# A change to a kernel

A Trainium2 kernel in raw Bass. Each change is traced through the code before it is run; then its result is given, and at the end why.

## The inputs

From the reference program:

~~~python
D_MODEL = 1024
BATCH = 1
SEQ = 256
DEPTH = 2
CHUNK = 64
Q_BLOCK = 128
EPS = 1e-6
MASK_VALUE = -1e30
TINY = 1e-30
H_A = 4
DK_A = D_MODEL // 16
DV_A = 2 * DK_A
ROT_DIM = DK_A // 4
ROPE_THETA = 500000.0
H_B = 4
DK_B = D_MODEL // 16
DV_B = D_MODEL // 16
C_WIDTH = D_MODEL // 4
CONV_WIDTH = 3
D_MIX = H_A * DV_A + H_B * DV_B + C_WIDTH
SPLIT_SIZES = (H_A * 2 * DK_A, H_A * 2 * DK_A, H_A * DV_A,
               H_B * DK_B, H_B * DK_B, H_B * DV_B, H_B * DV_B,
               C_WIDTH, C_WIDTH, C_WIDTH)
D_IN = H_A * (4 * DK_A + DV_A) + H_B * (2 * DK_B + 2 * DV_B) + 3 * C_WIDTH
N_GROUPS = 4
EXPERTS_PER_GROUP = 8
N_EXPERTS = N_GROUPS * EXPERTS_PER_GROUP
TOP_K_INNER = 2
D_EXPERT = D_MODEL // 2
MOE_BLOCK = 256
kernel_name = "hymba_style_hybrid_diffattn_hgrn2_shortconv_hmoe"
_drawn_inputs = setup_inputs
def setup_inputs(seed: int = 0) -> dict:
    key = jax.random.key(seed)
    ks = jax.random.split(key, 24)
    f32 = jnp.float32
    def nrm(k, shape, scale):
        return jax.random.normal(k, shape, f32) * scale
    def gain(k, shape):
        return 1.0 + 0.02 * jax.random.normal(k, shape, f32)
    x = jax.random.normal(ks[0], (BATCH, SEQ, D_MODEL), f32)
    offsets = jax.random.randint(ks[1], (BATCH, 1), 0, 64, dtype=jnp.int32) * CHUNK
    positions = (offsets + jnp.arange(SEQ, dtype=jnp.int32)[None, :]).astype(jnp.int32)
    return {
        "x": x,
        "positions": positions,
        "norm_mix_g": gain(ks[2], (DEPTH, D_MODEL)),
        "w_in": nrm(ks[3], (DEPTH, D_MODEL, D_IN), D_MODEL ** -0.5),
        "attn_q_norm_g": gain(ks[4], (DEPTH, DK_A)),
        "attn_k_norm_g": gain(ks[5], (DEPTH, DK_A)),
        "lambda_q1": nrm(ks[6], (DEPTH, DK_A), 0.1),
        "lambda_k1": nrm(ks[7], (DEPTH, DK_A), 0.1),
        "lambda_q2": nrm(ks[8], (DEPTH, DK_A), 0.1),
        "lambda_k2": nrm(ks[9], (DEPTH, DK_A), 0.1),
        "attn_subln_g": gain(ks[10], (DEPTH, DV_A)),
        "hgrn_lower_bounds": nrm(ks[11], (DEPTH, H_B * DK_B), 0.5),
        "hgrn_norm_g": gain(ks[12], (DEPTH, DV_B)),
        "conv_w": nrm(ks[13], (DEPTH, CONV_WIDTH, C_WIDTH), CONV_WIDTH ** -0.5),
        "w_out": nrm(ks[14], (DEPTH, D_MIX, D_MODEL), D_MIX ** -0.5),
        "norm_ffn_g": gain(ks[15], (DEPTH, D_MODEL)),
        "router_group_w": nrm(ks[16], (DEPTH, D_MODEL, N_GROUPS), D_MODEL ** -0.5),
        "router_group_b": nrm(ks[17], (DEPTH, N_GROUPS), 0.01),
        "router_expert_w": nrm(ks[18], (DEPTH, D_MODEL, N_EXPERTS), D_MODEL ** -0.5),
        "router_expert_b": nrm(ks[19], (DEPTH, N_EXPERTS), 0.01),
        "expert_w_gate": nrm(ks[20], (DEPTH, N_EXPERTS, D_MODEL, D_EXPERT), D_MODEL ** -0.5),
        "expert_w_up": nrm(ks[21], (DEPTH, N_EXPERTS, D_MODEL, D_EXPERT), D_MODEL ** -0.5),
        "expert_w_down": nrm(ks[22], (DEPTH, N_EXPERTS, D_EXPERT, D_MODEL), D_EXPERT ** -0.5),
    }
def setup_inputs(seed=0):
    import zlib
    import numpy as np
    out = dict(_drawn_inputs(seed))
    spreads = {}
    factors = {'attn_k_norm_g': 2.931,
     'hgrn_lower_bounds': 2.819,
     'hgrn_norm_g': 4.457,
     'router_group_b': 14.993,
     'router_expert_b': 10.726,
     'lambda_q2': 3.245,
     'attn_subln_g': 3.07,
     'norm_ffn_g': 3.719}
    for name, (base, spread) in spreads.items():
        noise = np.random.default_rng([zlib.crc32(name.encode()), seed]).standard_normal(out[name].shape)
        drawn = base * np.exp(spread * noise) if base else spread * noise
        out[name] = __import__('jax').numpy.asarray(drawn.astype(out[name].dtype))
    for name, factor in factors.items():
        out[name] = (out[name] * factor).astype(out[name].dtype)
    return out
~~~

## The kernel

This version passes the check below. Parts that the changes do not touch are left out, as marked.

~~~python
import math
from contextlib import ExitStack
import numpy as np
import concourse.bass as bass
from concourse import mybir
F32 = mybir.dt.float32
I32 = mybir.dt.int32
U32 = mybir.dt.uint32
ALU = mybir.AluOpType
ACT = mybir.ActivationFunctionType
AX = mybir.AxisListType.X
ds = bass.ds
P = 128
# ... lines 14 to 23 left out
    def __init__(self, sem, per, credit=0):
        self.sem, self.per, self.credit = sem, per, credit
    def after(self, turn, n):
        return turn * self.per + (n + self.credit)
class Chain:
    def __init__(self, signal, turn):
        self.own, self.turn, self.sem, self.n = signal, turn, signal.sem, 0
# ... lines 31 to 37 left out
def hybrid_trunk(nc, a, out):
    DEPTH, D = a["norm_mix_g"].shape
    SEQ = a["x"].shape[1]
    D_IN = a["w_in"].shape[2]
    TI = SEQ // P
    KT = D // P
# ... lines 44 to 59 left out
    CAP = 32
    UG = 4
# ... lines 62 to 71 left out
    with ctx:
        def sb(name, shape, dt=F32):
            return ctx.enter_context(nc.sbuf_tensor(name, shape, dt))
        def sig(name, per, credit=0):
            return Signal(ctx.enter_context(nc.semaphore(name)), per, credit)
# ... lines 77 to 81 left out
        ident = sb("ident", [P, P])
        before = sb("before", [P, P])
# ... lines 84 to 128 left out
        ye = u[:, 4:6, :].rearrange("p a n -> p (a n)")
        ye_last = u[:, 10, 0:2 * P]
# ... lines 131 to 133 left out
        gatT = u[:, 7, TI * P:2 * TI * P]
        gtmp_first = u[:, 8, 0:TI * P].rearrange("p (i c) -> p i c", i=TI)
        spread, spreadT = gtmp, u[:, 7, 0:TI * P]
        gat_both = u[:, 7, :]
        sil, silr, actv = ([u[:, b, n * P:n * P + P] for b in (8, 12)] for n in range(3))
        actT = [u[:, b, 3 * P:4 * P] for b in (8, 12)]
# ... lines 140 to 155 left out
        over = rt2[:, 128:128 + NE * (SEQ // CAP - 1)].rearrange("p (n m) -> p n m", n=NE)
# ... lines 157 to 172 left out
        thr_cap = col(144, SEQ // CAP - 1)
        thr_grp = col(152, MAXX // UG)
# ... lines 175 to 190 left out
        psum = ctx.enter_context(nc.psum_tensor("psum", [P, 8, 512], F32))
        bank = [psum[:, i, :] for i in range(8)]
# ... lines 193 to 214 left out
        PLACES = FIRST + SECOND + LATER * (GROUPS - 3) + LAST[0:UG - 1] + [LAST[UG - 1][0:1]]
# ... lines 216 to 218 left out
        def placed(l, slots):
            return tuple(place(l, s) for s in slots)
# ... lines 221 to 226 left out
        def down_tiles(s):
            if s == ASIDE:
                early = hT[:, :, :].rearrange("p (j k) t -> p j (k t)", j=2)
                return [early[:, j, :] for j in range(2)] + [x[:, j, :] for j in range(2)]
# ... lines 231 to 238 left out
        pos_in, rows_in, out_done = sig("pos_in", 0), sig("rows_in", 0), sig("out_done", 0)
# ... lines 240 to 244 left out
        ring_full = [sig(f"ring_full{s}", 16 * loads(s, NE - 1))
                     for s in range(R + 7)]
        masks_again = sig("masks_again", MASKS)
        up_half = [sig(f"up_half{n}", 16) for n in range(2)]
# ... lines 249 to 256 stand in the diff
        rstd_ok, row_ps, row_sb = sig("rstd_ok", 1), sig("row_ps", 1), sig("row_sb", 1)
        proj_ps, cols_sb, proj_sb = sig("proj_ps", 13), sig("cols_sb", 2), sig("proj_sb", 11)
        hg_dve, hg_act, hg_qk = sig("hg_dve", 2), sig("hg_act", 3), sig("hg_qk", 1)
        z_diff, z_exp, z_ok = sig("z_diff", 8), sig("z_exp", 8), sig("z_ok", 8)
# ... lines 261 to 277 left out
        class Experts:
            def __init__(self, t, full):
# ... lines 280 to 282 left out
                self.gat_ps, self.gat_sb = sig(t + "gat_ps", 1), sig(t + "gat_sb", 1)
                self.gu_ps, self.gu_exp, self.act_ok = sig(t + "gu_ps", 4, 2), sig(t + "gu_exp", 4), sig(t + "act_ok", 4)
                self.ye_ps, self.ye_act, self.ye_dve = sig(t + "ye_ps", 4, 2), sig(t + "ye_act", 4), sig(t + "ye_dve", 4)
                self.scat_ps = sig(t + "scat_ps", 4)
# ... lines 287 to 291 left out
        IN_TURN = [(part, i) for i in range(UG) for part in ("up", "down")]
        OVERLAPPED = [("up", 0), ("up", 1), ("down", 0), ("up", 2), ("down", 1), ("up", 3), ("down", 2), ("down", 3)]
        LAST_TURN = [("up", 0), ("up", 1), ("down", 0), ("up", 2), ("down", 1), ("down", 2)]
        GU_BANK = (4, 6)
        SUM_BANK = (0, 1, 2, 3)
# ... lines 297 to 299 left out
        def extra_groups(e, l):
            e.wait_ge(routed.sem, routed.after(l, 1))
            settle(e)
            count = e.value_load(xinfo[0:1, l:l + 1, 0:1], min_val=0, max_val=MAXX // UG)
            prior = e.value_load(xinfo[0:1, l:l + 1, 1:2], min_val=0, max_val=DEPTH * MAXX // UG)
            return count, prior
        def projected(name):
            return PROJECTED.index(name) + 1
        def evicted(name):
            return [n for n in PROJECTED if n not in BY_COLUMNS].index(name) + 1
        def stream_ready(e, l, i):
# ... lines 311 to 317 stand in the diff
        def by_feature(name):
            return a[name].rearrange("l (p k) -> p l k", k=KT)
        @block.sync
        def _(e):
# ... lines 322 to 327 left out
            def first_section(l):
# ... lines 329 to 332 left out
                for n in range(4):
                    part = slice(2 * n, 2 * n + 2)
# ... lines 335 to 347 left out
            for n, name in enumerate(("lambda_q1", "lambda_k1", "lambda_q2", "lambda_k2")):
                e.dma_start(lamv[:, n, :, :], rows(name)).then_inc(params_in.sem, 16)
            for n, name in enumerate(("attn_q_norm_g", "attn_k_norm_g")):
                e.dma_start(qkg[:, n, :, :], rows(name)).then_inc(params_in.sem, 16)
            e.dma_start(subg[:, :, :], rows("attn_subln_g")).then_inc(params_in.sem, 16)
            e.dma_start(hng[:, :, :], rows("hgrn_norm_g")).then_inc(params_in.sem, 16)
# ... lines 354 to 360 left out
            for l in range(DEPTH):
# ... lines 362 to 369 left out
                def half_down(dst, s, ex, half):
                    src = a["expert_w_down"][l:l + 1, ds(ex, 1)].rearrange("l e (p j) n -> p (l e j) n", p=P)
                    e.dma_start(dst, src[:, 2 * half:2 * half + 2, :]).then_inc(ring_full[s].sem, 16)
                def unit(full, S, turn, i, ex, at=LATER, back=2):
# ... lines 374 to 377 left out
                    e.wait_ge(S.ye_ps.sem, S.ye_ps.after(turn, i + 1 - back))
                    part(full, sd, ex, 2)
                first = l * GROUPS
                if l:
# ... lines 382 to 384 left out
                    e.wait_ge(main.ye_ps.sem, main.ye_ps.after(first, -2))
# ... lines 386 to 389 left out
                if l:
                    e.wait_ge(main.ye_ps.sem, main.ye_ps.after(first, -1))
# ... lines 392 to 402 left out
                for n, name in enumerate(("cb", "bi1")):
# ... lines 404 to 425 left out
                e.wait_ge(op_ps.sem, op_ps.after(l, 4))
                part(ring_full, place(l, FIRST[2][0]), 2, 0)
                part(ring_full, place(l, FIRST[2][1]), 2, 1)
# ... lines 429 to 434 stand in the diff
                e.wait_ge(gate_read.sem, gate_read.after(l, 1))
                part(ring_full, gate_slot, 4, four.index(gate_slot))
                e.wait_ge(gate_read.sem, gate_read.after(l, 2))
                part(ring_full, place(l, FIRST[1][0]), 4, 1 - four.index(gate_slot))
                e.wait_ge(main.ye_ps.sem, main.ye_ps.after(first, 1))
# ... lines 440 to 444 left out
                e.wait_ge(main.ye_ps.sem, main.ye_ps.after(first, 3))
# ... lines 446 to 452 left out
                e.wait_ge(main.ye_ps.sem, main.ye_ps.after(first + 1, 1))
                part(ring_full, seven[2], 7, 2)
                with e.Fori(2, GROUPS - 1) as g:
                    for i in range(UG):
                        unit(ring_full, main, l * GROUPS + g, i, g * UG + i)
                count, prior = extra_groups(e, l)
                with e.If(count > 0):
                    with e.Fori(0, count) as t:
                        e.wait_ge(main.scat_ps.sem, main.scat_ps.after(l * GROUPS + GROUPS - 1, 0))
                        for i in range(UG):
                            ex = e.value_load(xinfo[0:1, l:l + 1, ds(t * UG + (2 + i), 1)], min_val=0, max_val=NE - 1)
                            unit(xring_full, extra, prior + t, i, ex)
                        e.wait_ge(extra.scat_ps.sem, extra.scat_ps.after(prior + t, 4))
                        settle(e)
                last = l * GROUPS + GROUPS - 1
                for i in range(UG - 1):
                    unit(ring_full, main, last, i, (GROUPS - 1) * UG + i, LAST, 3)
                sg, su, sd = placed(l, LAST[UG - 1])
                e.wait_ge(main.gu_ps.sem, main.gu_ps.after(last, UG - 3))
                part(ring_full, sg, NE - 1, 0)
                w_up = a["expert_w_up"][l:l + 1, NE - 1:NE].rearrange("l e (p k) n -> p (l e k n)", k=KT)
                for half in range(2):
                    c = slice(half * SLOT // 2, half * SLOT // 2 + SLOT // 2)
                    e.dma_start(slot(su)[:, c], w_up[:, c]).then_inc(up_half[half].sem, 16)
                e.wait_ge(main.ye_ps.sem, main.ye_ps.after(last, UG - 3))
                w_down = a["expert_w_down"][l:l + 1, NE - 1:NE].rearrange("l e (p j) n -> p (l e j n)", p=P)
                for half in range(2):
# ... lines 480 to 488 stand in the diff
                e.wait_ge(cols_sb.sem, cols_sb.after(l, 1))
                nc.gpsimd.memset(sT, 0.0).then_inc(cleared.sem, 1)
                nc.gpsimd.memset(restart, 1.0).then_inc(restart_ok.sem, 1)
# ... lines 492 to 528 left out
            def level_masks(e, c):
# ... lines 530 to 533 left out
                for n, B in enumerate(LEVELS[1:], 1):
                    nc.gpsimd.memset(second_blocks(n, B), 1.0).then_inc(c.step(), 1)
                e.wait_ge(c.sem, c.last())
                for n, B in enumerate(LEVELS[1:], 1):
# ... lines 538 to 541 left out
                for n, B in enumerate(LEVELS[1:], 1):
# ... lines 543 to 546 left out
            nc.gpsimd.memset(ident[:, :], 0.0).then_inc(made.step(), 1)
# ... lines 548 to 555 left out
            nc.gpsimd.affine_select(out=ident[:, :], in_=ident[:, :], compare_op=ALU.not_equal, fill=1.0,
# ... lines 557 to 561 left out
            nc.gpsimd.iota(thr_cap, [[CAP, SEQ // CAP - 1]], base=CAP, channel_multiplier=0, allow_small_or_imprecise_dtypes=True).then_inc(made.step(), 1)
            nc.gpsimd.iota(thr_grp, [[UG, MAXX // UG]], base=0, channel_multiplier=0, allow_small_or_imprecise_dtypes=True).then_inc(made.step(), 1)
# ... lines 564 to 581 left out
        def _(e):
            T = nc.tensor
            for S in (main, extra):
                e.sem_inc(S.gu_ps.sem, 2)
                e.sem_inc(S.ye_ps.sem, 2)
            e.wait_ge(const_ok.sem, ONES_MADE)
# ... lines 588 to 593 stand in the diff
                        last = T.transpose(bank[2 * i + half][:, k * P:k * P + P], rows[:, 4 * half + k, :], ident[:, :])
                    last.then_inc(ht_ps.sem, 1)
            def gate_transposes(S, turn, spread_too=False):
                e.wait_ge(S.gat_ok.sem, S.gat_ok.after(turn, 1))
                if spread_too:
                    for i in range(TI):
                        T.transpose(bank[7][:, i * P:i * P + P], spread[:, i, :], ident[:, :])
                for i in range(TI):
                    last = T.transpose(bank[7][:, (TI + i) * P:(TI + i) * P + P], gat[:, i, :], ident[:, :])
                last.then_inc(S.gat_ps.sem, 1)
            def gathered(S, turn):
                e.wait_ge(S.sel_ok.sem, S.sel_ok.after(turn, 1))
                for half in range(2):
                    for k in range(4):
                        for i in range(TI):
                            last = T.matmul(bank[GU_BANK[half]][:, k * P:k * P + P], h[:, i, 4 * half + k, :], sel[:, i, :],
                                            start=(i == 0), stop=(i == TI - 1))
                    last.then_inc(S.gath_ps.sem, 1)
            def last_experts(l, turn, slots, loaded):
# ... lines 613 to 619 stand in the diff
                def half_up(part, ks):
                    for k in ks:
                        for j in range(4):
                            last = T.matmul(bank[LAST_GU[part]][CAP * j:CAP * j + CAP, 0:P],
# ... lines 624 to 660 stand in the diff
                    expert_units(S, turn, order[0:2], slots, loaded, True)
                    gate_transposes(S, turn)
                    expert_units(S, turn, order[2:], slots, loaded, True)
                else:
                    gate_transposes(S, turn)
                    expert_units(S, turn, order, slots, loaded)
                e.wait_ge(S.gat_sb.sem, S.gat_sb.after(turn, 1))
                e.wait_ge(S.ye_act.sem, S.ye_act.after(turn, 4))
                e.wait_ge(S.ye_dve.sem, S.ye_dve.after(turn, 4))
# ... lines 670 to 676 stand in the diff
                    if part == "up":
                        e.wait_ge(S.full[sg].sem, loaded(sg, i))
                        e.wait_ge(S.full[su].sem, loaded(su, i))
                        if first_group and i < 2:
                            halves = [[slot(s)[:, k * 512:k * 512 + 512] for k in range(KT)] if s != IN_ROWS else up_rows for s in (sg, su)]
                            for part in range(2):
                                for k in range(KT):
                                    if i == 0 and part == 0 and k % 4 == 0:
                                        e.wait_ge(S.xg_ok.sem, S.xg_ok.after(turn, 1 + k // 4))
                                    for j in range(4):
                                        last = T.matmul(bank[GU_BANK[i]][CAP * j:CAP * j + CAP, P * part:P * part + P],
                                                        xg[:, k, CAP * i:CAP * i + CAP], halves[part][k][:, P * j:P * j + P],
                                                        start=(k == 0), stop=(k == KT - 1))
                                last.then_inc(S.gu_ps.sem if part else gate_read.sem, 1)
                            continue
                        gate_up = ring[:, sg:su + 1:su - sg, :].rearrange("p a (k n) -> p a k n", k=KT)
                        for k in range(KT):
                            if i == 0 and k % 4 == 0:
                                e.wait_ge(S.xg_ok.sem, S.xg_ok.after(turn, 1 + k // 4))
                            for j in range(4):
                                last = T.matmul(bank[GU_BANK[i % 2]][CAP * j:CAP * j + CAP, 0:2 * P], xg[:, k, CAP * i:CAP * i + CAP],
                                                gate_up[:, :, k, P * j:P * j + P], start=(k == 0), stop=(k == KT - 1))
                        last.then_inc(S.gu_ps.sem, 1)
                        continue
                    e.wait_ge(S.act_ok.sem, S.act_ok.after(turn, i + 1))
                    if i:
                        e.wait_ge(S.ye_act.sem, S.ye_act.after(turn, i))
                        e.wait_ge(S.ye_dve.sem, S.ye_dve.after(turn, i))
                    e.wait_ge(S.full[sd].sem, loaded(sd, i))
                    if sd == ASIDE:
                        e.wait_ge(S.full[IN_HT].sem, loaded(IN_HT, i))
                    down = down_tiles(sd)
                    for j in range(4):
                        for q in range(4):
                            last = T.matmul(bank[5][CAP * q:CAP * q + CAP, 0:2 * P], actT[i % 2][:, CAP * j:CAP * j + CAP],
                                            down[j][:, 2 * P * q:2 * P * q + 2 * P], start=(j == 0), stop=(j == 3))
                    last.then_inc(S.ye_ps.sem, 1)
            for l in range(DEPTH):
                stream_ready(e, l, 0)
# ... lines 716 to 721 left out
                def project_rows(W, name):
                    i = int(name[2])
                    for k in range(KT):
                        last = T.matmul(bank[PROJ_BANK[name]][:, :], hT[:, k, i * P:i * P + P], W[:, k, :],
                                        start=(k == 0), stop=(k == KT - 1))
                    last.then_inc(proj_ps.sem, 1)
                def project_columns(W, name, pair):
                    for c in range(2):
                        for k in range(KT):
                            c0 = pair * 256 + c * P
                            last = T.matmul(bank[PROJ_BANK[name]][:, c * SEQ:c * SEQ + SEQ], W[:, k, c0:c0 + P], hT[:, k, :],
# ... lines 733 to 738 left out
                def level(n):
# ... lines 740 to 745 left out
                    for pair in range(HP):
                        for i in range(1 if n == 8 else TI):
                            c, o = pair * SEQ + i * P, (pair * TI + i) * P
                            if n not in (0, 8):
                                last = T.matmul(bank[LEVEL_BANK[n]][:, o:o + P], left[:, c:c + P],
                                                apart[n % 2][:, pair * TI + i, :, :], start=True, stop=True)
                                continue
                            for hh in range(2):
# ... lines 754 to 756 left out
                                last = T.matmul(bank[ENDS_BANKS[n // 8][hh]][:, o:o + P], left[64 * hh:64 * hh + 64, c:c + P],
                                                right[64 * hh:64 * hh + 64, cr:cr + P], start=True, stop=True)
                    last.then_inc(lev_ps.sem, 1)
                def qk_transposes(i):
                    e.wait_ge(qk_ok.sem, qk_ok.after(l, i + 1))
                    for j in range(2):
                        for hd in range(HA):
                            last = T.transpose(bank[QKT_BANKS[i][j]][:, hd * P:hd * P + P], qk[:, j, i, hd * P:hd * P + P], ident[:, :])
                        last.then_inc(qkt_ps.sem, 1)
                def scores(i):
                    e.wait_ge(qkt_sb.sem, qkt_sb.after(l, 2 * i + 2))
                    n = (i + 1) * P
                    for hd in range(HA):
                        for c in range(2):
                            at, o = (c, hd * n) if i == 0 else (2 * c + hd // 2, hd % 2 * n)
                            last = T.matmul(bank[SCORE_BANKS[i][at]][:, o:o + n], qkT[64 * c:64 * c + 64, hd, i * P:i * P + P],
                                            qkT[64 * c:64 * c + 64, HA + hd, 0:n], start=True, stop=True)
                    last.then_inc(sc_ps.sem, 1)
                def weight_transposes(n, pairs):
                    for at, (hd, c) in enumerate(pairs):
                        last = T.transpose(bank[WT_BANK[n]][:, at * P:at * P + P], att_w[:, hd, c * P:c * P + P], ident[:, :])
# ... lines 778 to 819 left out
                if l == 0:
                    e.wait_ge(rows_in.sem, 32)
                    T.transpose(bank[0][:, 0:DEPTH * 8], prow, ident[0:DEPTH * 8, 0:DEPTH * 8]).then_inc(pro_pe.sem, 1)
# ... lines 823 to 883 left out
                for i in range(TI):
                    for hd in range(HB):
                        pair, hh, o = hd // 2, hd % 2, (i * HB + hd) * DB
                        last = T.matmul(bank[OB_BANK][:, o:o + DB], sT[:, hh, pair * TI + i, :],
                                        bib[:, i, hd * DB:hd * DB + DB], start=True, stop=(i == 0))
                        if i:
                            last = T.matmul(bank[OB_BANK][:, o:o + DB], far[:, hh, pair, :],
# ... lines 891 to 899 left out
                for i in range(TI):
                    for c in range(2):
                        last = T.transpose(bank[OBT_BANK][:, (c * TI + i) * P:(c * TI + i) * P + P],
                                           ob[:, i * 256 + c * P:i * 256 + c * P + P], ident[:, :])
# ... lines 904 to 906 left out
                project_out(0, (4, 5), final=True)
                oa_transposes(1)
                project_out(1, (4, 5))
                def router_logits(i):
                    if i == 0:
                        e.wait_ge(router_in.sem, 16 * (1 + 4 * DEPTH))
                    for k in range(KT):
                        if k % 4 == 0:
                            e.wait_ge(ht_sb.sem, ht_sb.after(l, 5 + 2 * i + k // 4))
                        last = T.matmul(bank[4][:, i * 64:i * 64 + NE + NG], hT[:, k, i * P:i * P + P], wr[:, l, k, :],
# ... lines 917 to 921 left out
                    transposed_rows(i, x[:, i, :].rearrange("p (c k) -> p k c", k=KT))
                stream_rows(0)
                e.wait_ge(oat_sb.sem, oat_sb.after(l, 2))
                project_out(1, (0, 1, 2, 3), final=True)
# ... lines 926 to 942 stand in the diff
                def turn_loaded(g):
                    return lambda s, i: ring_full[s].after(l, 16 * (loads(place(l, s), 2 * UG - 1) + i // 2 - 3)) + g * 32
                e.wait_ge(h_ok.sem, h_ok.after(l, 2))
                experts(main, l * GROUPS, OVERLAPPED, first, unit_loaded(0))
# ... lines 947 to 950 left out
                with e.If(count > 0):
                    with e.Fori(0, count) as t:
                        e.wait_ge(main.scat_ps.sem, main.scat_ps.after(l * GROUPS + GROUPS - 1, 0))
                        experts(extra, prior + t, IN_TURN, later, lambda s, i: xring_full[s].after(prior + t, 16 * (i // 2 + 1)))
                last_experts(l, l * GROUPS + GROUPS - 1, final, unit_loaded(GROUPS - 1))
        @block.scalar
        def _(e):
            A = nc.scalar.activation
            def experts(S, turn, order):
                ahead = 2 if order is OVERLAPPED else 0
                expert_units(S, turn, order[0:ahead])
                e.wait_ge(S.gat_ps.sem, S.gat_ps.after(turn, 1))
                A(gatT, bank[7][:, TI * P:2 * TI * P], ACT.Copy).then_inc(S.gat_sb.sem, 1)
                expert_units(S, turn, order[ahead:])
            def last_experts(l, turn):
                S, i = main, UG - 1
                e.wait_ge(S.gat_ps.sem, S.gat_ps.after(turn, 1))
                A(gat_both, bank[7][:, :], ACT.Copy).then_inc(S.gat_sb.sem, 1)
                expert_units(S, turn, LAST_TURN)
                e.wait_ge(gate_ps.sem, gate_ps.after(l, 1))
# ... lines 971 to 976 stand in the diff
                        e.wait_ge(S.gu_ps.sem, S.gu_ps.after(turn, i + 1))
                        A(sil[i % 2], bank[GU_BANK[i % 2]][:, 0:P], ACT.Exp, scale=-1.0).then_inc(S.gu_exp.sem, 1)
                        continue
                    e.wait_ge(S.ye_ps.sem, S.ye_ps.after(turn, i + 1))
                    for q in range(2):
                        last = A(ye[CAP * i:CAP * i + CAP, 2 * P * q:2 * P * q + 2 * P], bank[5][CAP * q:CAP * q + CAP, 0:2 * P], ACT.Copy)
                    last.then_inc(S.ye_act.sem, 1)
            for l in range(DEPTH):
                def row_squares(n, i):
                    if n:
                        e.wait_ge(sums_ok.sem, sums_ok.after(l, n))
                    A(x_junk, x[:, i, :], ACT.Square, accum_out=ssq[:, i:i + 1]).then_inc(sums_ok.sem, 1)
                def copy_out(name):
                    e.wait_ge(proj_ps.sem, proj_ps.after(l, projected(name)))
                    dst, src = u[:, ROW_OF[name], :], bank[PROJ_BANK[name]][:, :]
                    if name in ("cb", "cc", "cx"):
                        A(dst, src, ACT.Copy).then_inc(proj_sb.sem, 1)
                    else:
                        i = int(name[2])
                        A(dst, src, ACT.Copy, scale=rstd[:, i:i + 1]).then_inc(proj_sb.sem, 1)
                def decays(n):
# ... lines 998 to 1001 left out
                    if n == 8:
                        zv, dv, gv = (t.rearrange("p (h c t) -> p h c t", c=4, t=CHUNK) for t in (Z, hg[:, D_, :], hg[:, G_, :]))
                        A(zv[:, :, 0:2, :], dv[:, :, 0:2, :], ACT.Exp, scale=-1.0)
                        A(zv[:, :, 2, :], gv[:, :, 2, :], ACT.Exp)
                        A(zv[:, :, 3, :], dv[:, :, 3, :], ACT.Exp).then_inc(z_exp.sem, 1)
                        return
                    zv, dv, gv = (t.rearrange("p (b o t) -> p b o t", o=2, t=LEVELS[n]) for t in (Z, hg[:, D_, :], hg[:, G_, :]))
                    A(zv[:, :, 0, :], dv[:, :, 0, :], ACT.Exp, scale=-1.0)
                    A(zv[:, :, 1, :], (gv if LEVELS[n] == CHUNK else dv)[:, :, 1, :], ACT.Exp).then_inc(z_exp.sem, 1)
                def qk_squares(i):
# ... lines 1012 to 1014 left out
                    A(smf[:, 0:2 * 512].rearrange("p (j n) -> p j n", j=2), qk[:, :, i, :], ACT.Square).then_inc(qk_sq.sem, 1)
                def qkt_out(i):
                    for j in range(2):
                        e.wait_ge(qkt_ps.sem, qkt_ps.after(l, 2 * i + j + 1))
                        A(qkT[:, HA * j:HA * j + HA, i * P:i * P + P], bank[QKT_BANKS[i][j]][:, :].rearrange("p (h c) -> p h c", h=HA),
                          ACT.Copy).then_inc(qkt_sb.sem, 1)
                def softmax_exp(i):
# ... lines 1022 to 1025 left out
                    for m in range(HC):
                        at, o = (m // HA, m % HA * n) if i == 0 else (m // 2, m % 2 * n)
                        last = A(sm[:, m, 0:n], bank[SCORE_BANKS[i][at]][:, o:o + n], ACT.Exp, bias=negmax[:, i * HC + m:i * HC + m + 1],
                                 scale=DK ** -0.5, accum_out=denom[:, i * HC + m:i * HC + m + 1])
                    last.then_inc(exp_ok.sem, 1)
                def wt_out(n):
                    e.wait_ge(wt_ps.sem, wt_ps.after(l, n + 1))
                    A(wT[:, 4 * n:4 * n + 4, :], bank[WT_BANK[n]][:, :].rearrange("p (h c) -> p h c", h=4), ACT.Copy).then_inc(wt_sb.sem, 1)
                def oa_squares(i):
# ... lines 1035 to 1037 left out
                    for hd in range(HA):
                        last = A(oa_junk[:, hd, :], bank[PV_BANK[i]][:, hd * DV:hd * DV + DV], ACT.Square,
                                 accum_out=oa_ms[:, 4 * i + hd:4 * i + hd + 1])
                    last.then_inc(oa_sq.sem, 1)
                for i in range(TI):
                    stream_ready(e, l, i)
                    row_squares(i, i)
                e.wait_ge(row_ps.sem, row_ps.after(l, 1))
                A(rstd_row[:, :], bank[6][:, 0:SEQ], ACT.Copy).then_inc(row_sb.sem, 1)
                copy_out("aq0")
                copy_out("aq1")
                if l == 0:
                    e.wait_ge(pro_dve.sem, 1)
                    A(sinb[:, :, :], ang.rearrange("p (i n) -> p i n", i=TI), ACT.Sin)
                    A(cosb[:, :, :], angc.rearrange("p (i n) -> p i n", i=TI), ACT.Sin).then_inc(pro_act.sem, 1)
                    e.wait_ge(pro_dve.sem, 3)
                    A(lbt, lbt, ACT.Exp).then_inc(pro_act.sem, 1)
                e.wait_ge(cols_sb.sem, cols_sb.after(l, 1))
                A(hg[:, Z0_, :], bq, ACT.Exp, scale=-1.0).then_inc(hg_act.sem, 1)
                e.wait_ge(hg_dve.sem, hg_dve.after(l, 1))
                A(hg[:, Z0_ + 1, :], hg[:, D_, :], ACT.Exp, scale=-1.0).then_inc(hg_act.sem, 1)
# ... lines 1059 to 1062 left out
                A(hg[:, G_, :], hg[:, G_, :], ACT.Ln)
                A(hg[:, Z0_, :], hg[:, Z0_, :], ACT.Ln, scale=1.0 / LN_CUT).then_inc(hg_act.sem, 1)
                if l == 0:
                    e.wait_ge(lam_sum.sem, 1)
                    A(lam_e, lam_s, ACT.Exp).then_inc(lam_exp.sem, 1)
# ... lines 1068 to 1091 left out
                A(egate.rearrange("p (i n) -> p i n", i=TI), bib[:, :, HB * DB:2 * HB * DB], ACT.Exp, scale=-1.0).then_inc(gate_exp.sem, 1)
# ... lines 1093 to 1101 left out
                def oat_out(i):
                    e.wait_ge(oat_ps.sem, oat_ps.after(l, i + 1))
                    A(mixT[:, 0:4, i * P:i * P + P], bank[OAT_BANK[i]][:, :].rearrange("p (h c) -> p h c", h=4), ACT.Copy).then_inc(oat_sb.sem, 1)
# ... lines 1105 to 1111 left out
                A(mixT[:, 4:6, :], bank[OBT_BANK][:, :].rearrange("p (c t) -> p c t", c=2), ACT.Copy).then_inc(obt_sb.sem, 1)
                oat_out(1)
                for i in range(TI):
                    e.wait_ge(x_mixed.sem, x_mixed.after(l, 2 * i + 2))
                    row_squares(TI + i, i)
                    A(h[:, i, :, :], x[:, i, :].rearrange("p (c k) -> p k c", k=KT), ACT.Copy).then_inc(h_ok.sem, 1)
                e.wait_ge(top_g.sem, top_g.after(l, 1))
                for i in range(TI):
                    last = A(rjunk[:, i, :], lg[:, i, NE:NE + NG], ACT.Exp, bias=nmg[:, i:i + 1], accum_out=expsum[:, i:i + 1])
                last.then_inc(exp_g.sem, 1)
                e.wait_ge(top_e.sem, top_e.after(l, 1))
                A(edif, edif, ACT.Exp).then_inc(exp_e.sem, 1)
                experts(main, l * GROUPS, OVERLAPPED)
# ... lines 1125 to 1127 left out
                with e.If(count > 0):
                    with e.Fori(0, count) as t:
                        e.wait_ge(main.scat_ps.sem, main.scat_ps.after(l * GROUPS + GROUPS - 1, 0))
# ... lines 1131 to 1133 left out
        def _(e):
# ... lines 1135 to 1193 left out
            def experts(S, turn, order, codes, l, chain_turn, meanwhile=None, prepare=None):
# ... lines 1195 to 1197 left out
                expert_units(S, turn, order, c)
                c.end()
            def last_experts(l, turn):
                S, i, c = main, UG - 1, Chain(last_dve, l)
                e.wait_ge(main.dve.sem, main.dve.after(l * (GROUPS - 1) + GROUPS - 2, DVE_G))
                gathered(S, turn, codes, l, c, None, None, True)
                expert_units(S, turn, LAST_TURN, c)
                (gate, up), r = (bank[b][:, 0:P] for b in LAST_GU), silr[i % 2]
                e.wait_ge(S.gu_exp.sem, S.gu_exp.after(turn, UG))
# ... lines 1207 to 1210 left out
                TT(r, gate, r, ALU.mult).then_inc(c.step(), 1)
                e.wait_ge(S.gu_ps.sem, S.gu_ps.after(turn, UG))
                e.wait_ge(c.sem, c.last())
                TT(actv[i % 2], up, r, ALU.mult).then_inc(c.step(), 1)
# ... lines 1215 to 1232 stand in the diff
                for i in range(TI):
                    TS(sel[:, i, :], iota[:, :], codes[:, i:i + 1], rstd[:, i:i + 1], ALU.is_equal, ALU.mult).then_inc(c.step(), 1)
                for i in range(TI):
                    TS(other[:, i, :], iota[:, :], codes[:, TI + i:TI + i + 1], rstd[:, i:i + 1], ALU.is_equal, ALU.mult).then_inc(c.step(), 1)
# ... lines 1237 to 1246 left out
                if spread_too:
                    TT(gat, gat, other, ALU.add).then_inc(c.step(), 1)
                    e.wait_ge(c.sem, c.last())
                    for i in range(TI):
                        last = V.tensor_copy(spread[:, i, :].rearrange("p (q s) -> p q s", q=4),
                                             gat[:, i, CAP * (UG - 1):CAP * UG].unsqueeze(1).to_broadcast([P, 4, CAP]))
# ... lines 1253 to 1255 left out
                TS(codes, codes, -float(UG * CAP), None, ALU.add).then_inc(c.step(), 1)
                for half in range(2):
                    e.wait_ge(S.gath_ps.sem, S.gath_ps.after(turn, half + 1))
                    TT(xg[:, 4 * half:4 * half + 4, :], bank[GU_BANK[half]][:, :].rearrange("p (k c) -> p k c", k=4),
                       gffn[:, l, 4 * half:4 * half + 4].unsqueeze(2).to_broadcast([P, 4, P]), ALU.mult).then_inc(S.xg_ok.sem, 1)
                if meanwhile:
                    meanwhile()
            def expert_units(S, turn, order, c):
                for part, i in order:
                    if part == "up":
                        gu, r = bank[GU_BANK[i % 2]], silr[i % 2]
                        e.wait_ge(S.gu_exp.sem, S.gu_exp.after(turn, i + 1))
                        TS(r, sil[i % 2], 1.0, None, ALU.add).then_inc(c.step(), 1)
                        e.wait_ge(c.sem, c.last())
                        V.reciprocal(r, r).then_inc(c.step(), 1)
                        e.wait_ge(c.sem, c.last())
                        TT(r, gu[:, 0:P], r, ALU.mult).then_inc(c.step(), 1)
                        e.wait_ge(c.sem, c.last())
                        TT(actv[i % 2], gu[:, P:2 * P], r, ALU.mult).then_inc(c.step(), 1)
                        e.wait_ge(c.sem, c.last())
                        V.transpose(actT[i % 2].rearrange("p (j c) -> p j c", j=4),
                                    actv[i % 2].rearrange("p (r j) -> p j r", j=4)).then_inc(S.act_ok.sem, 1)
                        continue
                    e.wait_ge(S.ye_ps.sem, S.ye_ps.after(turn, i + 1))
                    for q in range(2, 4):
                        last = V.tensor_copy(ye[CAP * i:CAP * i + CAP, 2 * P * q:2 * P * q + 2 * P], bank[5][CAP * q:CAP * q + CAP, 0:2 * P])
                    last.then_inc(S.ye_dve.sem, 1)
            for l in range(DEPTH):
# ... lines 1284 to 1311 left out
                def take_transposed(n, gain):
                    i, half = n % 4 // 2, n % 2
                    e.wait_ge(ht_ps.sem, ht_ps.after(l, n + 1))
                    TT(hT[:, 4 * half:4 * half + 4, i * P:i * P + P], bank[n % 4][:, :].rearrange("p (k c) -> p k c", k=4),
                       gain[:, l, 4 * half:4 * half + 4].unsqueeze(2).to_broadcast([P, 4, P]), ALU.mult).then_inc(ht_sb.sem, 1)
                def mixer_norm():
# ... lines 1318 to 1324 left out
                    for i in range(TI):
                        last = TS(diag[:, i, :], ident[:, :], rstd[:, i:i + 1], None, ALU.mult)
# ... lines 1327 to 1333 left out
                def residual(i):
                    for half in range(2):
                        e.wait_ge(op_ps.sem, op_ps.after(l, 2 * i + half + 1))
                        xs = x[:, i, half * 512:half * 512 + 512]
                        TT(xs, bank[2 * i + half][:, :], xs, ALU.add).then_inc(x_mixed.sem, 1)
# ... lines 1339 to 1406 left out
                def scaled(n):
# ... lines 1408 to 1415 left out
                    for hh in range(2):
                        rows = slice(64 * hh, 64 * hh + 64)
# ... lines 1418 to 1618 left out
                STT(codes, eidf, float(CAP), rank4, ALU.mult, ALU.add).then_inc(c.step(), 1)
                TS(full4, rank4, float(CAP), NO_SLOT, ALU.is_ge, ALU.mult).then_inc(c.step(), 1)
# ... lines 1621 to 1635 left out
                def extra_units():
                    TS(full4, rank4, float(CAP), NO_SLOT, ALU.is_lt, ALU.mult).then_inc(c.step(), 1)
                    e.wait_ge(c.sem, c.last())
                    TT(over, counts.unsqueeze(2).to_broadcast([P, NE, SEQ // CAP - 1]),
                       thr_cap.unsqueeze(1).to_broadcast([P, NE, SEQ // CAP - 1]), ALU.is_gt).then_inc(c.step(), 1)
# ... lines 1641 to 1658 left out
                    TS(base4, base4, float(CAP), -float(CAP), ALU.mult, ALU.add).then_inc(c.step(), 1)
# ... lines 1660 to 1698 left out
~~~

## The check

Each version is built for the chip and then run in the instruction-level simulator with its race detector on. The run must end, and the outputs must be finite and agree with the reference within bounds. A version can fail by a data race, a semaphore race, a deadlock, NaN or inf, wrong values, a read of memory that it has not written, or a refusal by the build. The simulator fills memory that was never written with NaN and refuses most reads of bytes that still belong to an earlier tile.

## Change 1, to the kernel above

~~~diff
--- before.py
+++ after.py
@@ -249,8 +249,9 @@
         down_half = [sig(f"down_half{n}", 16) for n in range(2)]
         early_part = [sig(f"early_part{n}", 16) for n in range(3)]
         gate_read = sig("gate_read", 2)
-        sum_added = sig("sum_added", 4)
-        gate_ps, tail_ps, tail_added = sig("gate_ps", 1), sig("tail_ps", TI), sig("tail_added", TI)
+        seed_ps = sig("seed_ps", 4)
+        gate_ps, tail_ps = sig("gate_ps", 1), sig("tail_ps", TI)
+        taken_dve, taken_act = sig("taken_dve", TI), sig("taken_act", TI)
         xring_full = [sig(f"xring_full{i}", 32) for i in range(R)]
         dve_m = sig("dve_m", DVE_M)
         sums_ok, h_ok, ht_ps, ht_sb = sig("sums_ok", 4), sig("h_ok", 2), sig("ht_ps", 8), sig("ht_sb", 8)
@@ -311,7 +312,8 @@
             if l == 0:
                 e.wait_ge(x_in[i].sem, 16)
             else:
-                e.wait_ge(tail_added.sem, tail_added.after(l - 1, i + 1))
+                e.wait_ge(taken_dve.sem, taken_dve.after(l - 1, i + 1))
+                e.wait_ge(taken_act.sem, taken_act.after(l - 1, i + 1))
         def rows(name):
             n = DEPTH * a[name].shape[1]
             return a[name].rearrange("l n -> (l n)").unsqueeze(0).to_broadcast([P, n]).rearrange("p (l n) -> p l n", l=DEPTH)
@@ -429,6 +431,7 @@
                 e.wait_ge(log_ps.sem, log_ps.after(l, 1))
                 half_down(hT[:, :, :].rearrange("p (j k) t -> p j (k t)", j=2), IN_HT, 3, 0)
                 e.wait_ge(h_ok.sem, h_ok.after(l, 2))
+                e.wait_ge(seed_ps.sem, seed_ps.after(l, 4))
                 half_down(x[:, :, :], ASIDE, 3, 1)
                 four, five, six, seven = (placed(l, slots) for slots in (SECOND_ODD if l % 2 else SECOND))
                 gate_slot = place(l, FIRST[0][0])
@@ -480,9 +483,11 @@
                     c = slice(half * SLOT // 2, half * SLOT // 2 + SLOT // 2)
                     e.dma_start(slot(sd)[:, c], w_down[:, c]).then_inc(down_half[half].sem, 16)
             for i in range(TI):
-                stream_ready(e, DEPTH, i)
-                e.dma_start(out[0][i * P:i * P + P], x[:, i, :]).then_inc(out_done.sem, 16)
-            e.wait_ge(out_done.sem, 16 * TI)
+                for half, taken in enumerate((taken_dve, taken_act)):
+                    c = slice(half * 512, half * 512 + 512)
+                    e.wait_ge(taken.sem, taken.after(DEPTH - 1, i + 1))
+                    e.dma_start(out[0][i * P:i * P + P, c], x[:, i, c]).then_inc(out_done.sem, 16)
+            e.wait_ge(out_done.sem, 16 * 2 * TI)
         @block.gpsimd
         def _(e):
             def cleared_buffers(e, l):
@@ -588,6 +593,9 @@
             for n in range(WARM_UP):
                 T.matmul(bank[7][:, 0:P], ones[:, :], ones[:, :], start=True, stop=True)
             e.wait_ge(const_ok.sem, IDENT_MADE)
+            def keep_warm(turns, b):
+                for n in range(turns):
+                    T.matmul(bank[b][:, :], ident[:, :], h[:, 0, 0:4, :], start=True, stop=True)
             def transposed_rows(i, rows):
                 for half in range(2):
                     for k in range(4):
@@ -613,7 +621,12 @@
                 S = main
                 gathered(S, turn)
                 gate_transposes(S, turn, True)
-                expert_units(S, turn, LAST_TURN, slots, loaded)
+                expert_units(S, turn, LAST_TURN[0:3], slots, loaded)
+                e.wait_ge(S.gat_sb.sem, S.gat_sb.after(turn, 1))
+                keep_warm(4, 7)
+                expert_units(S, turn, LAST_TURN[3:5], slots, loaded)
+                keep_warm(2, 7)
+                expert_units(S, turn, LAST_TURN[5:], slots, loaded)
                 i = UG - 1
                 sg, su, sd = slots[i]
                 W = [slot(n).rearrange("p (k n) -> p k n", k=KT) for n in (sg, su)]
@@ -624,37 +637,45 @@
                                             xg[:, k, CAP * i:CAP * i + CAP], W[part][:, k, P * j:P * j + P],
                                             start=(k == 0), stop=(k == KT - 1))
                     return last
+                def early_scatter(n):
+                    early = CAP * (UG - 1)
+                    T.matmul(bank[SUM_BANK[n]][:, :], gatT[0:early, n // 2 * P:n // 2 * P + P], ye[0:early, n % 2 * 512:n % 2 * 512 + 512],
+                             start=False, stop=False).then_inc(S.scat_ps.sem, 1)
+                def half_down(half):
+                    e.wait_ge(down_half[half].sem, down_half[half].after(l, 16))
+                    for j in (2 * half, 2 * half + 1):
+                        for q in range(4):
+                            last = T.matmul(bank[5][CAP * q:CAP * q + CAP, 0:2 * P], actT[i % 2][:, CAP * j:CAP * j + CAP],
+                                            down[j][:, 2 * P * q:2 * P * q + 2 * P], start=(j == 0), stop=(j == 3))
+                    return last
                 e.wait_ge(ring_full[sg].sem, loaded(sg, i))
                 half_up(0, range(KT)).then_inc(gate_ps.sem, 1)
-                e.wait_ge(S.gat_sb.sem, S.gat_sb.after(turn, 1))
+                e.wait_ge(S.ye_act.sem, S.ye_act.after(turn, UG - 1))
+                e.wait_ge(S.ye_dve.sem, S.ye_dve.after(turn, UG - 1))
+                early_scatter(0)
                 e.wait_ge(up_half[0].sem, up_half[0].after(l, 16))
                 half_up(1, range(0, 4))
                 e.wait_ge(up_half[1].sem, up_half[1].after(l, 16))
                 half_up(1, range(4, KT)).then_inc(S.gu_ps.sem, 1)
-                e.wait_ge(S.ye_act.sem, S.ye_act.after(turn, UG - 1))
-                e.wait_ge(S.ye_dve.sem, S.ye_dve.after(turn, UG - 1))
-                early = CAP * (UG - 1)
-                for n in range(4):
-                    T.matmul(bank[SUM_BANK[n]][:, :], gatT[0:early, n // 2 * P:n // 2 * P + P], ye[0:early, n % 2 * 512:n % 2 * 512 + 512],
-                             start=False, stop=True).then_inc(S.scat_ps.sem, 1)
+                early_scatter(1)
                 e.wait_ge(S.act_ok.sem, S.act_ok.after(turn, UG))
                 down = down_tiles(sd)
-                for j in range(4):
-                    if j % 2 == 0:
-                        e.wait_ge(down_half[j // 2].sem, down_half[j // 2].after(l, 16))
-                    for q in range(4):
-                        last = T.matmul(bank[5][CAP * q:CAP * q + CAP, 0:2 * P], actT[i % 2][:, CAP * j:CAP * j + CAP],
-                                        down[j][:, 2 * P * q:2 * P * q + 2 * P], start=(j == 0), stop=(j == 3))
-                last.then_inc(S.ye_ps.sem, 1)
-                e.wait_ge(sum_added.sem, sum_added.after(l, 4))
+                half_down(0)
+                early_scatter(2)
+                half_down(1).then_inc(S.ye_ps.sem, 1)
+                early_scatter(3)
                 e.wait_ge(S.ye_act.sem, S.ye_act.after(turn, UG))
                 e.wait_ge(S.ye_dve.sem, S.ye_dve.after(turn, UG))
-                for t in range(TI):
-                    for q in range(4):
-                        rows = slice(CAP * q, CAP * q + CAP)
-                        last = T.matmul(bank[4 * t + q][:, 0:2 * P], spreadT[rows, t * P:t * P + P], ye_last[rows, :],
-                                        start=True, stop=True)
-                    last.then_inc(tail_ps.sem, 1)
+                def last_scatter(t, q):
+                    rows = slice(CAP * q, CAP * q + CAP)
+                    return T.matmul(bank[SUM_BANK[2 * t + q // 2]][:, q % 2 * 2 * P:q % 2 * 2 * P + 2 * P], spreadT[rows, t * P:t * P + P],
+                                    ye_last[rows, :], start=False, stop=True)
+                for t, q in ((0, 0), (1, 1), (0, 2), (1, 3)):
+                    last_scatter(t, q)
+                for t, q in ((0, 1), (0, 3), (1, 0), (1, 2)):
+                    last = last_scatter(t, q)
+                    if q in (2, 3):
+                        last.then_inc(tail_ps.sem, 1)
             def experts(S, turn, order, slots, loaded):
                 gathered(S, turn)
                 if order is OVERLAPPED:
@@ -670,7 +691,7 @@
                 for n in range(4):
                     i, half = n // 2, n % 2
                     T.matmul(bank[SUM_BANK[n]][:, :], gatT[:, i * P:i * P + P], ye[:, half * 512:half * 512 + 512],
-                             start=(order is OVERLAPPED), stop=False).then_inc(S.scat_ps.sem, 1)
+                             start=False, stop=False).then_inc(S.scat_ps.sem, 1)
             def expert_units(S, turn, order, slots, loaded, first_group=False):
                 for part, i in order:
                     sg, su, sd = slots[i]
@@ -926,17 +947,16 @@
                 router_logits(0)
                 stream_rows(1)
                 router_logits(1)
-                def keep_warm(turns):
-                    for n in range(turns):
-                        T.matmul(bank[0][:, :], ident[:, :], h[:, 0, 0:4, :], start=True, stop=True)
-                e.wait_ge(h_ok.sem, h_ok.after(l, 1))
-                keep_warm(4)
+                for n in range(4):
+                    T.matmul(bank[SUM_BANK[n]][:, :], ident[:, :], x[:, n // 2, n % 2 * 512:n % 2 * 512 + 512],
+                             start=True, stop=False).then_inc(seed_ps.sem, 1)
                 e.wait_ge(picks_ok.sem, picks_ok.after(l, 1))
                 T.matmul(bank[5][:, 0:TI * NE], before[:, :], picks[:, :, :], start=True, stop=False)
                 T.matmul(bank[5][:, NE:2 * NE], ones[:, :], picks[:, 0, :], start=False, stop=True).then_inc(rank_ps.sem, 1)
                 T.matmul(bank[7][:, 0:NE], ones[:, :], picks[:, 0, :], start=True, stop=False)
                 T.matmul(bank[7][:, 0:NE], ones[:, :], picks[:, 1, :], start=False, stop=True).then_inc(count_ps.sem, 1)
-                keep_warm(2)
+                e.wait_ge(h_ok.sem, h_ok.after(l, 1))
+                keep_warm(2, 6)
                 first, second, later, final = ([placed(l, slots) for slots in group] for group in (FIRST, SECOND_ODD if l % 2 else SECOND, LATER, LAST))
                 def unit_loaded(g):
                     return lambda s, i: ring_full[s].after(l, 16 * loads(place(l, s), g * UG + i))
@@ -971,6 +991,9 @@
                 A(sil[i % 2], bank[LAST_GU[0]][:, 0:P], ACT.Exp, scale=-1.0).then_inc(S.gu_exp.sem, 1)
                 e.wait_ge(S.ye_ps.sem, S.ye_ps.after(turn, UG))
                 A(ye_last[0:P // 2, :], bank[5][0:P // 2, 0:2 * P], ACT.Copy).then_inc(S.ye_act.sem, 1)
+                for t in range(TI):
+                    e.wait_ge(tail_ps.sem, tail_ps.after(l, t + 1))
+                    A(x[:, t, 512:1024], bank[SUM_BANK[2 * t + 1]][:, :], ACT.Copy).then_inc(taken_act.sem, 1)
             def expert_units(S, turn, order):
                 for part, i in order:
                     if part == "up":
@@ -1215,18 +1238,11 @@
                 e.wait_ge(c.sem, c.last())
                 V.transpose(actT[i % 2].rearrange("p (j c) -> p j c", j=4),
                             actv[i % 2].rearrange("p (r j) -> p j r", j=4)).then_inc(S.act_ok.sem, 1)
-                for n in range(4):
-                    e.wait_ge(S.scat_ps.sem, S.scat_ps.after(turn, n + 1))
-                    i, half = n // 2, n % 2
-                    xs, total = (v.rearrange("p (c k) -> p c k", k=KT) for v in (x[:, i, half * 512:half * 512 + 512], bank[SUM_BANK[n]][:, :]))
-                    TT(xs, total, h[:, i, :, half * 64:half * 64 + 64].rearrange("p k c -> p c k"), ALU.add).then_inc(sum_added.sem, 1)
                 e.wait_ge(S.ye_ps.sem, S.ye_ps.after(turn, UG))
                 V.tensor_copy(ye_last[P // 2:P, :], bank[5][P // 2:P, 0:2 * P]).then_inc(S.ye_dve.sem, 1)
-                e.wait_ge(sum_added.sem, sum_added.after(l, 4))
                 for t in range(TI):
                     e.wait_ge(tail_ps.sem, tail_ps.after(l, t + 1))
-                    xs = x[:, t, :].rearrange("p (q n) -> p q n", q=4)
-                    TT(xs, psum[:, 4 * t:4 * t + 4, 0:2 * P], xs, ALU.add).then_inc(tail_added.sem, 1)
+                    V.tensor_copy(x[:, t, 0:512], bank[SUM_BANK[2 * t]][:, :]).then_inc(taken_dve.sem, 1)
                 c.end()
             def gathered(S, turn, codes, l, c, meanwhile=None, prepare=None, spread_too=False):
                 other = gtmp_first if prepare else gtmp
~~~

### Trace

1. Hunks in order.
- Signals: `sum_added` and `tail_added` go; `seed_ps` (4), `taken_dve` (2) and `taken_act` (2) come.
- `stream_ready` waits on both taken signals.
- Sync: `seed_ps` is awaited before the DMA into `x` (ASIDE).
- Output: four half-row DMAs, `out_done` to 64.
- PE: `keep_warm(turns, b)` is hoisted and takes a bank.
- `last_experts`, PE: `LAST_TURN` is cut 0:3, 3:5, 5:, with warm matmuls in bank 7. The early scatters are spread out, the down product is halved, and the last scatters accumulate in banks 0-3.
- Group scatters always use `start=False`.
- Routing: four identity matmuls seed banks 0-3 from `x`; the warm matmuls move to bank 6.
- ACT copies banks 1 and 3 to `x[:, t, 512:1024]`; DVE copies banks 0 and 2 to `x[:, t, 0:512]`, and its adds of `h` go.

2. Values of the seed. `T.matmul(bank[SUM_BANK[n]], ident, x[:, n // 2, n % 2 * 512: ...], start=True)` gives x itself. n=0 is row block 0, columns 0:512, bank 0; n=3 is block 1, columns 512:1024, bank 3. Group scatters use the same mapping, `i, half = n // 2, n % 2`. The old code added `h`, a rearranged Copy of `x`, through a c/k permutation that restored native column order. The same sum results, in fp32. The seed goes through the PE with first_mm, which is the form the Trainium skill's PSUM page asks for a nonzero seed.

3. Does a later `start=True` clear those bits? After the seeds, rank products go to bank 5, counts to 7, warm-up to 6, gathers to 4 and 6, down to 5, gate transposes to 7. Extra groups scatter with `start=False` too. The old `keep_warm` wrote bank 0 with `start=True`; that would have destroyed the seed, but its bank is now 6 or 7. Each seed spans all 512 columns and four quadrants, so every scatter accumulates.

4. Are banks 0-3 free at the seed? Their last users are the residual reads and the ffn transposes, read by DVE in `take_transposed`. `router_logits(1)` at k=4 waits `ht_sb.after(l, 5 + 2 + 1)`, that is all 8. The seed follows in PE order, so the reads are finished. `x` is final too, because the transposes behind the last four of those eight reads took the mixed `x`. The exact wait in `stream_rows` is not printed.

5. Can the DMA replace `x` before the seed has read it? Sync waits `seed_ps.after(l, 4)` and `h_ok` 2 before `half_down(x...)`. PE increments once per seed, 4 per layer. PE needs no DMA after that point to reach the seeds, so no cycle appears.

6. Warm matmuls. In routing, `keep_warm(2, 6)` reads `h[:, 0, 0:4, :]` after `h_ok` 1, and row block 0 is written by then. Bank 6's mixer readers fed `mixT` and the final output projection already waited for that; the bank tables are left out. In the last group bank 7 is read by ACT `gat_both`, and `gat_sb` is awaited before `keep_warm(4, 7)`. `LAST_GU` is not printed, but its gate products come later on PE and DVE reads them after that. `h` was live here in the old code as well, since DVE added it. The next Copy of `x` into `h` waits `x_mixed`, which follows later PE work. The operand is 4*128 = 512 columns, matching the bank.

7. Order in `last_experts`. Cuts: up0, up1, down0 / up2, down1 / down2; the sequence is unchanged. Before `early_scatter(0)`, `ye_act` and `ye_dve` reach 3, so ye rows 0:96 are written and bank 5 is read out. `gat_sb` was awaited before. `half_down(0)` waits half 0 and runs j=0,1; `half_down(1)` runs j=2,3 with start false and stop at j=3. The early scatters between them use other banks and leave bank 5's bits alone. `down` and `i` are bound before the closures run. `scat_ps` still gets four increments, as its `per` requires.

8. Mutual waits at the tail: DVE used to wait for `scat_ps` before `ye_ps`. Now DVE and ACT wait `ye_ps` UG, given by `half_down(1)`; each copies half of `ye_last`; PE waits both counts at 4; then `tail_ps`. No engine waits for something behind itself.

9. Last scatters. q=0 goes to bank 2t, columns 0:256; q=1 to bank 2t, 256:512; q=2 to bank 2t+1, 0:256; q=3 to bank 2t+1, 256:512. Bank 5's quadrant q held output columns 256q, so columns agree. Every column gets one addition with stop.
Do different row tiles meet in one bank? The operands lie on partitions 32q, hence row tile q, and the skill's PSUM page warns that two row tiles writing one bank × quadrant together collide. Issue order with (bank, row): (0,0), (2,1), (1,2), (3,3), (0,1), (1,3), (2,0), (3,2). The fifth uses row 1, busy with the second matmul, which was issued after the first; matmuls start and end in program order. The sixth needs row 3 and so comes after the fourth, which follows the third (bank 1). The seventh needs row 0; bank 2's earlier writer is the second, already behind the fifth. The eighth needs row 2; bank 3's writer, the fourth, is behind the sixth. Thus occupied row tiles separate each pair, though no semaphore does. Whether the detector demands more is open.

10. Does that also hold against `early_scatter(3)` into bank 3? It spans partitions 0:96 and may still run when PE waits for `ye_last`. That wait contains an ACT and a DVE copy, and the row-0 matmul must follow it; the row-3 matmul to bank 3 is fourth, after users of rows 0, 1 and 2.

11. Release to the readers. `last.then_inc` fires for (0,3) and (1,2): `tail_ps` is 1 after banks 0 and 1 are complete, 2 after banks 2 and 3. (0,1) is before (0,3), (1,0) before (1,2), and completion is in order. DVE reads banks 0, 2 and ACT reads 1, 3, so they never share a bank; PE writes 2 and 3 while 0 and 1 are read. Both copies are PSUM to SBUF fp32, legal.

12. `x` written by two engines: disjoint columns. Its down-weight bytes were read by PE long before `tail_ps`. In layer 1 `stream_ready` waits both signals at `after(0, i+1)`, so `x` rows and banks 2i, 2i+1 are both free before transposes of block i. ACT also waits its own `taken_act` before squaring.

13. Output: each half waits its writer, counts after(1, 1) and after(1, 2); four DMAs of 16 make 64, equal to `16 * 2 * TI`. A total over one semaphore is sound.

14. Weighing: no printed line gives a missing wait or a wrong value. The riskiest access is the second write of each sum bank from another row tile, closed by the order `((0, 1), (0, 3), (1, 0), (1, 2))` rather than by a semaphore. If the version fails, a PSUM conflict there is the likeliest cause; the forecast is a pass.

Verdict before the run: it passes the check (chance of passing: 77 in 100).

### Result

The version failed with a data race.

~~~text
PsumBankConflict: PSUM bank conflict (core 0): PE WRITE(psum) and the earlier PE WRITE(psum) both use PSUM bank 0, partitions 0-31, and nothing orders them: the earlier instruction is PE instruction #2182 and engine PE is only synchronized with PE instructions through #2180. PSUM collision: two Tensor Engine matmuls from different row tiles (stationary operands at SBUF partitions 0 and 32, tiling mode 32x128) write the same PSUM bank quadrant (partitions 0-127 and 0-127) without ordering. The PE array runs different row tiles of one tiling mode concurrently; on trn2 this is NRT error 1004 (PSUM_COLLISION) at 4 or more fp32 columns per matmul and silently wrong sums at 1-2 columns.
Prior Instruction I-2689 :  PE Matmult wait:S[m_ye_dve]>=32 out=[dt.float32@psum_set:[[4096, 128], [1, 256]]] in=[dt.float32@work_set+8192:[[9728, 32], [1, 256]], dt.float32@work_set+6656:[[9728, 32], [1, 128]]] start_tensor_calc=False stop_tensor_calc=True tile_size=(32, 128) tile_position=(0, 0) 
Current Instruction I-2693 :  PE Matmult out=[dt.float32@psum_set+256:[[4096, 128], [1, 256]]] in=[dt.float32@work_set+319488:[[9728, 32], [1, 256]], dt.float32@work_set+317952:[[9728, 32], [1, 128]]] start_tensor_calc=False stop_tensor_calc=True tile_size=(32, 128) tile_position=(32, 0) 
~~~

## Trying a fix

The message names two PE writes of bank 0: prior I-2689, `last_scatter(0, 0)`, row tile at partition 0, columns 0:256, and current I-2693, `last_scatter(0, 1)`, row tile at 32, columns 256:512. Four matmuls separate them by number, but PE is synchronized only through #2180 and the prior is #2182. The change folded four banks per `t` into `SUM_BANK[2 * t + q // 2]`, so each bank gets two row tiles; step 9 wrongly took busy row tiles for ordering. Disjoint columns do not help. Banks 1, 2 and 3 repeat the slip. This repair makes PE wait for the first four writes: one increment on `(1, 3)` covers all, as matmuls complete in order. `early_scatter(3)`, partitions 0:96, likewise has no wait before `(1, 3)` in bank 3; its `scat_ps` count supplies one.

~~~diff
--- before.py
+++ after.py
@@ -252,4 +252,5 @@
         seed_ps = sig("seed_ps", 4)
         gate_ps, tail_ps = sig("gate_ps", 1), sig("tail_ps", TI)
+        tail_begun = sig("tail_begun", 1)
         taken_dve, taken_act = sig("taken_dve", TI), sig("taken_act", TI)
         xring_full = [sig(f"xring_full{i}", 32) for i in range(R)]
@@ -671,6 +672,9 @@
                     return T.matmul(bank[SUM_BANK[2 * t + q // 2]][:, q % 2 * 2 * P:q % 2 * 2 * P + 2 * P], spreadT[rows, t * P:t * P + P],
                                     ye_last[rows, :], start=False, stop=True)
+                e.wait_ge(S.scat_ps.sem, S.scat_ps.after(turn, 4))
                 for t, q in ((0, 0), (1, 1), (0, 2), (1, 3)):
-                    last_scatter(t, q)
+                    last = last_scatter(t, q)
+                last.then_inc(tail_begun.sem, 1)
+                e.wait_ge(tail_begun.sem, tail_begun.after(l, 1))
                 for t, q in ((0, 1), (0, 3), (1, 0), (1, 2)):
                     last = last_scatter(t, q)
~~~

Each batch of four touches four different banks, and the wait between the batches orders every second writer after its bank's first. Both awaited counts come from earlier PE matmuls, so neither can deadlock, and PE alone raises `tail_begun`, once per layer. One more semaphore is taken from the 256 on the core, of which some are reserved; the left-out declarations hide the total. A later fault in the copies into `x` or in bank 6 could still show, but the printed waits order them, so a pass is likely. Chance of passing: 88 in 100.

The patched version stopped with an error in the simulator.

~~~text
RuntimeError: I-2695: start=False matmul into psum outside an open accumulation group in that PSUM bank (none started, already stopped, or the data belongs to another group): missing start=True?
~~~

### A second try, on top of the first

The run shows the first fault gone: no bank conflict is reported, and a second fault that it hid now shows. I-2695 is likely `last_scatter(0, 1)`, formerly I-2693, moved by the two added waits. The seed opens one group over all 512 columns of bank 0 with `start=True`, and the scatters keep it open. Then `last_scatter(0, 0)` carries `stop=True` and closes it, so `(0, 1)` adds with `start=False` to a stopped group. The change set `stop=True` on both writes of each bank; all four banks share this. This repair stops only on the second write. `start=True` there would clear the bits and lose the sum. The rank products in bank 5 show that a stop on part of the columns serves: the first spans `0:TI * NE`, the stopping one only `NE:2 * NE`.

~~~diff
--- before.py
+++ after.py
@@ -668,15 +668,15 @@
                 e.wait_ge(S.ye_act.sem, S.ye_act.after(turn, UG))
                 e.wait_ge(S.ye_dve.sem, S.ye_dve.after(turn, UG))
-                def last_scatter(t, q):
+                def last_scatter(t, q, stop):
                     rows = slice(CAP * q, CAP * q + CAP)
                     return T.matmul(bank[SUM_BANK[2 * t + q // 2]][:, q % 2 * 2 * P:q % 2 * 2 * P + 2 * P], spreadT[rows, t * P:t * P + P],
-                                    ye_last[rows, :], start=False, stop=True)
+                                    ye_last[rows, :], start=False, stop=stop)
                 e.wait_ge(S.scat_ps.sem, S.scat_ps.after(turn, 4))
                 for t, q in ((0, 0), (1, 1), (0, 2), (1, 3)):
-                    last = last_scatter(t, q)
+                    last = last_scatter(t, q, False)
                 last.then_inc(tail_begun.sem, 1)
                 e.wait_ge(tail_begun.sem, tail_begun.after(l, 1))
                 for t, q in ((0, 1), (0, 3), (1, 0), (1, 2)):
-                    last = last_scatter(t, q)
+                    last = last_scatter(t, q, True)
                     if q in (2, 3):
                         last.then_inc(tail_ps.sem, 1)
~~~

Every sum bank now sees one start from the seed, then additions without a stop, and one stop on its last write, before `tail_ps` lets ACT or DVE read. Values are unchanged, since the stop has no effect on the sums. The remaining risk is a check that wants the first half's columns stopped by a write of their own, or a later fault in the copies into `x`; the bank 5 pattern speaks against the former. Chance of passing: 88 in 100.

The patched version passed the check.

The run confirms both patches together; the patched version was not run on a chip. The `tail_begun` wait cures the first fault; it also orders `(0, 1)` after `(1, 3)`, which write different banks and need no order between them. "Four matmuls separate them" is false: three stand between. "The run shows the first fault gone" says too much: that run stopped at I-2695, likely the first of the four second writes, so the pairs in the other banks were shown ordered only by the last run. The `scat_ps` wait was not tested alone.

## Why change 1 failed

The deciding rule is in the message and in the Trainium skill's PSUM page: software must order writes of different row tiles to one bank. Before the change, `bank[4 * t + q]` gave each tail matmul a bank of its own, so no pair met.

The second rule is the simulator's: here the `stop=True` on the first write closes the sum bank's group, and the second write, a `start=False` matmul over the same partitions, needs it open. On hardware the stop flag has no effect.

A run on the chip could fail too: the page measured error 1004 at four or more fp32 columns, here 256. Whether the three matmuls between really keep this pair apart was not run.

The trace in hindsight. Step 9 found the exact pair, (0,0) and (0,1) in bank 0, then closed it with "Thus occupied row tiles separate each pair, though no semaphore does". It assumed that a busy row tile delays a later matmul until the earlier bank writer is done. "Matmuls start and end in program order" does not give that: the skill's TensorE page has different row tiles start about 4 ns apart and overlap, and back to back the fill of one matmul overlaps the drain of the one before.

Step 9 also passed "Every column gets one addition with stop" without asking what the first stop does to the bank's open group. That was the second fault.

Step 14 repeated the first error, calling the access "closed by the order"; its "no printed line gives a missing wait" is false, since the printed tail has no wait between the two writes of a bank. Step 10 leaned on the same argument for (1,3) against `early_scatter(3)`. Its wait on `ye_act` and `ye_dve` does not imply that scatter's completion, since those counts need only `half_down(1)`, issued before it. No message names that pair; the patched version waits for it on `scat_ps`.

To carry over. When matmuls from different row tiles of one tiling mode write the same PSUM bank and quadrant, whether they accumulate or not and whichever columns they write, look for a semaphore wait or an explicit drain that orders the later write after the earlier one's completion. One wait may cover several pairs; PE issue order and other matmuls placed between them do not count. Then, for the simulator's check, see that the stop flag stands only on the last write of the bank's group.
